# A change to a kernel

A Trainium2 kernel in Tile. Each change is traced through the code before it is run; then its result is given, and at the end why.

## The inputs

From the reference program:

~~~python
D_MODEL = 1024
BATCH = 1
SEQ = 256
DEPTH = 2
N_MIXERS = 2
N_POOL_LAYERS = (DEPTH + 1) // 2
N_ATTN_LAYERS = DEPTH // 2
ALPHA = (2.0 * DEPTH) ** 0.25
BETA = (8.0 * DEPTH) ** -0.25
LN_EPS = 1e-5
POOL_WINDOWS = (2, 4, 8, 16)
N_GROUPS = len(POOL_WINDOWS)
GROUP_W = D_MODEL // N_GROUPS
HEAD_DIM = 64
N_HEADS = D_MODEL // (2 * HEAD_DIM)
V_DIM = 2 * HEAD_DIM
D_ATTN = N_HEADS * V_DIM
Q_BLOCK = 128
NUM_BUCKETS = 32
MAX_EXACT = NUM_BUCKETS // 2
MAX_DISTANCE = 128
D_FF = ((int(math.ceil(8 * D_MODEL / 3)) + 255) // 256) * 256
DEPTH_2 = 1
N_HEADS_A = 8
N_HEADS_B = 8
D_A = N_HEADS_A * HEAD_DIM
D_B = N_HEADS_B * HEAD_DIM
N_IDX_HEADS = 8
IDX_DIM = 64
D_RNN = 512
N_RNN_BLOCKS = 8
RNN_BLOCK = D_RNN // N_RNN_BLOCKS
CONV_WIDTH = 4
LRU_C = 8.0
D_FF_2 = 4 * D_MODEL
MOBA_BLOCK = 256
MOBA_TOPK = 3
DSA_MAX_TOPK = 256
N_BUCKETS = 32
N_BRANCHES = 3
N_ATTN_HEADS = N_HEADS_A + N_HEADS_B
EPS = 1e-6
NEG = -1e30
D_IN = sum(IN_SPLITS)
_drawn_inputs = setup_inputs
def setup_inputs(seed=0):
    out = dict(first_inputs(seed))
    for name, value in second_inputs(seed + 1).items():
        if name != "x":
            out[name + "_2"] = value
    return out
def setup_inputs(seed=0):
    import zlib
    import numpy as np
    out = dict(_drawn_inputs(seed))
    spreads = {}
    factors = {'pool_scale': 4.373, 'subln_g': 5.042, 'b_r_2': 8.0, 'b_i_2': 6.576}
    for name, (base, spread) in spreads.items():
        noise = np.random.default_rng([zlib.crc32(name.encode()), seed]).standard_normal(out[name].shape)
        drawn = base * np.exp(spread * noise) if base else spread * noise
        out[name] = __import__('jax').numpy.asarray(drawn.astype(out[name].dtype))
    for name, factor in factors.items():
        out[name] = (out[name] * factor).astype(out[name].dtype)
    return out
~~~

## The kernel

This version passes the check below. Parts that the changes do not touch are left out, as marked.

~~~python
import math
from contextlib import ExitStack
import numpy as np
import concourse.bass as bass
import concourse.tile as tile
from concourse import mybir
from concourse.masks import make_identity
from concourse._compat import with_exitstack
F32 = mybir.dt.float32
F32R = mybir.dt.float32r
AF = mybir.ActivationFunctionType
ALU = mybir.AluOpType
PSUM = bass.MemoryType.PSUM
P = 128
D = 1024
T = 256
KT = D // P
D_FF = 2816
D_FF_2 = 4096
ALPHA = 4.0 ** 0.25
LN_EPS = 1e-5
EPS = 1e-6
LAMBDA_INIT = 0.8 - 0.6 * math.exp(-0.3)
NEG = -1e30
MARK = -3e38
IDX_SCALE = (8 ** -0.5) * (64 ** -0.5)
GELU_C = math.sqrt(2.0 / math.pi)
WINDOWS = (2, 4, 8, 16)
NREL = 383
W_BUFS = 4
RAW_BUFS = 5
QA, KA, VA, QB, KB, VB, QI, KI, XC, YC, GT = 0, 512, 1024, 1536, 2048, 2560, 3072, 3584, 3656, 4168, 4680
class Stream:
    def __init__(self, nc, pool, units):
        self.nc, self.pool, self.units = nc, pool, units
        self.raw, self.w, self.done = {}, {}, set()
        self.n_dma = self.n_split = self.n_used = 0
    def advance(self, n_dma=None, n_split=None):
        n_dma = 2 * len(self.units) if n_dma is None else n_dma
        n_split = len(self.units) if n_split is None else n_split
        while True:
            if self.n_dma < n_dma and self.n_dma < 2 * self.n_split + RAW_BUFS:
                i = self.n_dma
                src, (n, f) = self.units[i // 2]
                raw = self.pool.tile([P, n // 2, f], F32, tag="raw", name=f"raw{i}", bufs=RAW_BUFS)
# ... lines 46 to 50 left out
            if i < min(self.n_dma // 2, n_split) and (i < W_BUFS or self._free(i)):
                n, f = self.units[i][1]
                wh = self.pool.tile([P, n, f], F32R, tag="wh", name=f"wh{i}", bufs=W_BUFS)
                wl = self.pool.tile([P, n, f], F32R, tag="wl", name=f"wl{i}", bufs=W_BUFS)
                for h in range(2):
                    c = slice(h * (n // 2), (h + 1) * (n // 2))
                    raw = self.raw.pop(2 * i + h)
                    self.nc.scalar.copy(wh[:, c], raw)
                    self.nc.vector.tensor_sub(wl[:, c], raw, wh[:, c].bitcast(F32))
                self.w[i] = (wh, wl)
# ... lines 61 to 63 left out
    def _free(self, i):
        return len(self.done) > i - W_BUFS
    def take(self, n=1):
        out = []
        for _ in range(n):
            i = self.n_used
            assert i in self.w, f"unit {i} not loaded"
            out.append((i,) + self.w[i])
            self.n_used += 1
        return out
    def release(self, *us):
        for u in us:
            self.done.add(u[0])
        self.advance()
class Side:
    def __init__(self):
        self.active = []
    def add(self, gen, delay=0, after=(), first=False):
        self.active.insert(0 if first else len(self.active), [delay, gen, after])
        return gen
    def running(self, gens):
        return any(g in gens for _, g, _ in self.active)
    def tick(self):
        for e in list(self.active):
            if self.running(e[2]):
                continue
            if e[0]:
                e[0] -= 1
            elif next(e[1], self) is self:
                self.active.remove(e)
    def drain(self, *gens):
        while self.active if not gens else self.running(gens):
            self.tick()
@with_exitstack
def model_kernel(ctx: ExitStack, tc: tile.TileContext, a: dict, out: bass.AP, stop=None):
    nc = tc.nc
    sb = ctx.enter_context(tc.tile_pool(name="sb", bufs=1))
    ps = ctx.enter_context(tc.tile_pool(name="ps", bufs=1, space=PSUM))
    dr = ctx.enter_context(tc.tile_pool(name="dr", bufs=1, space=bass.MemoryType.DRAM))
    ctx.enter_context(tc.manual_schedule())
    uid = [0]
    BANKS = {"acc": 4, "mm": 2, "tr": 2}
    BUFS = {"rn": 6, "at": 8, "qk": 6, "gt": 4, "hh": 7, "hl": 7, "sm": 24, "bc": 4}
    def nm(s):
        uid[0] += 1
        return f"{s}_{uid[0]}"
    def bank(tag):
        return ps.tile([P, 512], F32, tag=tag, name=nm(tag), bufs=BANKS[tag])
    def gen(tag="rn", shape=(512,), dt=F32):
        return sb.tile([P] + list(shape), dt, tag=tag, name=nm(tag), bufs=BUFS[tag])
    def small(n):
        return gen("sm", (n,))
    def flat(t_):
        return t_.rearrange("p a b -> p (a b)")
    def pair(b):
        return b.rearrange("p (j c) -> p j c", j=2)
    side = Side()
    xs = [sb.tile([P, D], F32, name=f"x{t}") for t in range(2)]
    x2 = a["x"][0]
    band = [gen("qk", (4, P)) for _ in range(2)]
    tail = gen("qk", (4, 16))[0:16]
    x_tail = [gen("qk")[0:16] for _ in range(2)]
    load = nc.sync.dma_start
    load(xs[0][:, 0:512], x2[0:P, 0:512])
    load(band[0], a["c_band"][:, :, 0:P])
    load(xs[0][:, 512:D], x2[0:P, 512:D])
    def bcast(src, n=D):
        t_ = gen("bc", (n,))
        load(t_, bass.AP(src.tensor, src.offset, [[0, P], [1, n]]))
        return t_
    units = []
    def u_cols(w, c0, n=256):
        units.append((w.rearrange("(k p) f -> p k f", p=P)[:, :, c0:c0 + n], [w.shape[0] // P, n]))
    def u_rows(w, r0):
        units.append((w[r0:r0 + 256].rearrange("(k p) f -> p k f", p=P), [2, D]))
    def u_ffn(mats, down, n_a):
        nch = down.shape[0] // 256
        for c in range(nch):
            for m in mats:
                u_cols(m, c * 256)
            if c == n_a:
                for j in range(n_a):
                    u_rows(down, j * 256)
            elif c > n_a:
                u_rows(down, (c - 1) * 256)
        u_rows(down, (nch - 1) * 256)
# ... lines 150 to 154 left out
        u_cols(a["w_qkv"][0], 1024 + j * 256)
    u_cols(a["w_qkv"][0], 2048 + 768)
    for j in range(4):
        u_rows(a["w_o"][0], j * 256)
    u_ffn([a["w_gate"][1], a["w_up"][1]], a["w_down"][1], 2)
    w_in = a["w_in_2"][0]
    for c0 in (VA, VA + 256, VB, VB + 256):
        u_cols(w_in, c0)
    u_cols(w_in, KI, 72)
    for c0 in (QI, QI + 256, QA, KA, QA + 256, KA + 256, XC, YC, XC + 256, YC + 256, QB, KB, QB + 256, KB + 256):
        u_cols(w_in, c0)
    branches = (a["w_pa_2"][0], a["w_pb_2"][0], a["w_pc_2"][0])
    def u_gate(i, j):
        u_cols(w_in, GT + i * D + j * 256)
    def u_branch(i, j):
        u_cols(branches[i], j * 256)
    for i in (0, 2):
        for j in range(2):
            u_gate(i, j)
            u_branch(i, j)
    u_gate(1, 0)
    u_gate(1, 1)
    for j in range(4):
        if j > 1:
            for i in (0, 2):
                u_gate(i, j)
                u_branch(i, j)
            u_gate(1, j)
        u_branch(1, j)
        if j:
            u_rows(a["w_o_2"][0], (j - 1) * 256)
    u_rows(a["w_o_2"][0], 3 * 256)
    u_ffn([a["w_up_2"][0]], a["w_down_2"][0], 4)
    st = Stream(nc, sb, units)
    pw_raw = [sb.tile([P, 4, 256], F32, tag="raw", name=f"pw{h}", bufs=RAW_BUFS) for h in range(2)]
    pscale = bcast(a["pool_scale"][0])
# ... lines 191 to 194 left out
    load(tail, a["c_band"][112:P, :, P:144])
    for h in range(2):
        load(x_tail[h], x2[112:P, h * 512:(h + 1) * 512])
    ln_gb = bcast(a["ln_mix_g"][0]), bcast(a["ln_mix_b"][0])
    st.advance(3, 0)
    ident = sb.tile([P, P], F32, name="ident")
    make_identity(nc, ident)
    mhalf = sb.tile([P, 1], F32, name="mhalf")
    nc.gpsimd.memset(mhalf, -0.5)
    XTh = sb.tile([P, KT, T], F32R, name="XTh")
    XTl = sb.tile([P, KT, T], F32R, name="XTl")
    def split_from(src, h, l, scale=None):
        if scale is None:
            nc.scalar.copy(h, src)
            nc.vector.tensor_sub(l, src, h.bitcast(F32))
        else:
            nc.scalar.activation(h, src, AF.Copy if isinstance(scale, float) else AF.Identity, scale=scale)
            nc.vector.scalar_tensor_tensor(l, src, scale, h.bitcast(F32), op0=ALU.mult, op1=ALU.subtract)
    def mm3(o, lh, ll, rh, rl, first, last):
        nc.tensor.matmul(o, lhsT=lh, rhs=rh, start=first, stop=False)
        nc.tensor.matmul(o, lhsT=lh, rhs=rl, start=False, stop=False)
        nc.tensor.matmul(o, lhsT=ll, rhs=rh, start=False, stop=last)
    def proj_a(o, t, u):
        _, wh, wl = u
        s = slice(t * P, (t + 1) * P)
        for k in range(KT):
            mm3(o, XTh[:, k, s], XTl[:, k, s], wh[:, k], wl[:, k], k == 0, k == KT - 1)
    def proj_b(u, xT=None, n=256):
        _, wh, wl = u
        b = bank("mm")
        o = pair(b)
        nk = wh.shape[1]
        for j in range((n + P - 1) // P):
            m = min(P, n - j * P)
            c = slice(j * P, j * P + m)
            for k in range(nk):
                x_h, x_l = (XTh[:, k], XTl[:, k]) if xT is None else (xT[k // 2][0][:, k % 2], xT[k // 2][1][:, k % 2])
                mm3(o[:m, j], wh[:, k, c], wl[:, k, c], x_h, x_l, k == 0, k == nk - 1)
            if xT is None or j:
                side.tick()
        return b
    def down(acc, t, parts, first, last, halves=(0, 1)):
        s = slice(t * P, (t + 1) * P)
        for h in halves:
            c = slice(h * 512, (h + 1) * 512)
            for i, ((hh, hl), (_, wh, wl)) in enumerate(parts):
                for k in range(2):
                    mm3(acc[t][h], hh[:, k, s], hl[:, k, s], wh[:, k, c], wl[:, k, c],
                        first and i == 0 and k == 0, last and i == len(parts) - 1 and k == 1)
        if len(halves) == 2:
            side.tick()
    def accs():
        return [[bank("acc") for _ in range(2)] for _ in range(2)]
    def hidden():
        return gen("hh", (2, 256), F32R), gen("hl", (2, 256), F32R)
    def rsqrt(v, eps=None):
        n = v.shape[-1]
        if eps is not None:
            r = small(n)
            nc.vector.tensor_scalar_add(r, v, eps)
            v = r
        r2 = small(n)
        nc.gpsimd.tensor_tensor(r2, v, mhalf.to_broadcast([P, n]) if n > 1 else mhalf, ALU.pow)
        return r2
    HALF = (slice(0, 512), slice(512, 1024))
    def x_transposed(src, t, h):
        b = bank("tr")
        for k in range(4):
            nc.tensor.transpose(b[:, k * P:(k + 1) * P], src[:, k * P:(k + 1) * P], ident)
        s = slice(t * P, (t + 1) * P)
        split_from(b.rearrange("p (k c) -> p k c", k=4), XTh[:, 4 * h:4 * h + 4, s], XTl[:, 4 * h:4 * h + 4, s])
    def residual(t, acc, alpha, sums=None, squares=None):
        x = xs[t]
        for h, c in enumerate(HALF):
            if alpha is None:
                nc.vector.tensor_add(x[:, c], x[:, c], acc[h])
            else:
                nc.vector.scalar_tensor_tensor(x[:, c], x[:, c], alpha, acc[h], op0=ALU.mult, op1=ALU.add,
                                               accum_out=sums[:, h:h + 1])
            if squares is not None:
                square(x[:, c], squares[:, h:h + 1])
    def square(x, acc_col, bias=0.0):
        nc.scalar.activation(gen(), x, AF.Square, bias=bias, scale=1.0 / 32.0, accum_out=acc_col)
    def ln(t, acc, g, b):
# ... lines 279 to 293 left out
    def rms_apply(t, ss, g):
        v = small(1)
        nc.vector.tensor_scalar(v, ss[:, 0:1], ss[:, 1:2], EPS, op0=ALU.add, op1=ALU.add)
        rstd = rsqrt(v)
        y = [gen(), gen()]
        for h, c in enumerate(HALF):
            nc.vector.scalar_tensor_tensor(y[h], xs[t][:, c], rstd, g[:, c], op0=ALU.mult, op1=ALU.mult)
        return y
    def end_ln(t, acc, gb):
        ln(t, acc[t], *gb)
        yield
        for h, c in enumerate(HALF):
            x_transposed(xs[t][:, c], t, h)
    def end_ln_rms(t, acc, gb, g):
        ss = small(2)
        ln(t, acc[t], *gb)
        for h, c in enumerate(HALF):
            square(xs[t][:, c], ss[:, h:h + 1])
        y = rms_apply(t, ss, g)
        yield
        for h in range(2):
            x_transposed(y[h], t, h)
    def end_rms(t, acc, g):
        ss = small(2)
        residual(t, acc[t], None, squares=ss)
        y = rms_apply(t, ss, g)
        yield
        for h in range(2):
            x_transposed(y[h], t, h)
    def end_out(t, acc, g):
        ss = small(2)
        residual(t, acc[t], None, squares=ss)
        y = rms_apply(t, ss, g)
        for h, c in enumerate(HALF):
            nc.sync.dma_start(out[0][t * P:(t + 1) * P, c], y[h])
        yield
# ... lines 330 to 352 left out
        def transposed(mid, cs, t):
            tb = bank("tr")
            for i in range(2 * len(cs)):
                nc.tensor.transpose(tb[:, i * P:(i + 1) * P], mid[:, i * P:(i + 1) * P], ident)
            s = slice(t * P, (t + 1) * P)
            for i, c in enumerate(cs):
                split_from(tb[:, i * 256:(i + 1) * 256].rearrange("p (k c) -> p k c", k=2),
                           hT[c][0][:, :, s], hT[c][1][:, :, s])
# ... lines 361 to 403 left out
        def post_a(b):
            s, m = gen(shape=(256,)), gen(shape=(256,))
            nc.scalar.activation(s, b[:, 0:256], AF.Silu)
            nc.vector.tensor_mul(m, s, b[:, 256:512])
            return m
        def gate_b(b):
            s = gen()
            nc.scalar.activation(s, b, AF.Silu)
            return s
        def post_b(s, b):
            nc.vector.tensor_mul(s, s, b)
            return s
        return ffn(2, D_FF // 256, 2, post_a, gate_b, post_b, end, pending, aside=aside)
    R0 = dr.tile([24, NREL], F32, name="R0")
    Rd = dr.tile([24, P, NREL], F32, name="Rd")
    Rd_ap = Rd[:]
    nlam = sb.tile([P, 1], F32, name="nlam")
    sg = sb.tile([P, 1], F32, name="sg")
# ... lines 422 to 424 left out
    def load_small():
        load(tbl[0:32, 0:8], a["rel_table"])
        load(tbl[0:32, 8:24], a["rel_bias_2"])
        nc.gpsimd.memset(tbl[32:33, :], NEG)
        load(oh, a["c_onehot"])
        lp = a["lam_p"][0]
        load(lamb, bass.AP(lp.tensor, lp.offset, [[0, P], [1, 256]]))
        load(sg, a["subln_g"].rearrange("a v -> v a"))
    def position_bias():
        rb = bank("tr")
        nc.tensor.matmul(rb[:24, :NREL], lhsT=tbl, rhs=oh, start=True, stop=True)
        R = gen("gt", (NREL,))[:24]
# ... lines 437 to 447 left out
    def spread_bias(h0):
        load(Rd[h0:h0 + 4], R0[h0:h0 + 4][:, None, :].to_broadcast([4, P, NREL]))
    def load_bias(h0):
        bt = sb.tile([P, 4, T], F32, tag="bias", name=nm("bias"), bufs=2)
        load(bt, bass.AP(Rd_ap.tensor, Rd_ap.offset + h0 * P * NREL + 127, [[NREL - 1, P], [P * NREL, 4], [1, T]]))
        return bt
    pw = sb.tile([P, 8, 256], F32R, tag="wh", name="pw", bufs=W_BUFS).bitcast(F32)
# ... lines 455 to 478 left out
    def end_pool(t, pb):
        ln(t, pb, *ln_gb)
        yield
        for h, c in enumerate(HALF):
            x_transposed(xs[t][:, c], t, h)
# ... lines 484 to 492 left out
    def dump():
        next(pending, None)
        for t in range(2):
            nc.sync.dma_start(out[0][t * P:(t + 1) * P], xs[t])
# ... lines 497 to 499 left out
    def load_ln(g, b):
        gb1.append((bcast(g), bcast(b)))
    pending = swiglu(lambda t, acc: end_ln(t, acc, gb1[-1]), pending, {
        2: load_small, 3: lambda: load_ln(a["ln_ffn_g"][0], a["ln_ffn_b"][0]), 4: position_bias,
        5: lambda: spread_bias(0), 6: lambda: spread_bias(4)})
    if stop == "ffn0":
        return dump()
    def v_proj(v, n, pending):
        us = st.take(n)
        for t in range(2):
            if t:
                next(pending, None)
            for j0 in range(0, n, 2):
                b = bank("mm")
                js = range(j0, min(j0 + 2, n))
                for j in js:
                    proj_a(b[:, (j - j0) * 256:(j - j0 + 1) * 256], t, us[j])
                    if t:
                        st.release(us[j])
                nc.scalar.copy(v[t][:, j0 * 256:js[-1] * 256 + 256], b[:, 0:256 * len(js)])
    def v_last(v):
        u = st.take()[0]
        b = bank("mm")
        for t in range(2):
            proj_a(b[:, t * 256:(t + 1) * 256], t, u)
            if t:
                for i in range(2):
                    nc.scalar.copy(v[i][:, 768:1024], b[:, i * 256:(i + 1) * 256])
            side.tick()
        st.release(u)
    def proj_t():
        u = st.take()[0]
        b = proj_b(u)
        o = gen("qk", (2, 256))
        nc.scalar.copy(flat(o), b)
        st.release(u)
        return o
    SPAN = (slice(0, P), slice(P, 3 * P))
    def softmax_start(qT, kT, j, bias_of):
        bs = [bank("acc") for _ in range(2)]
        for t in range(2):
            for c in range(2):
                r = slice(c * 64, (c + 1) * 64)
                nc.tensor.matmul(bs[c][:, SPAN[t]], lhsT=qT[r, j, t * P:(t + 1) * P], rhs=kT[r, j, 0:P * (t + 1)],
                                 start=True, stop=True)
        nmx, sm = small(4), small(4)
        s = [gen("at", (384,)), gen("at", (384,))]
        for t in range(2):
            for c in range(2):
                i = 2 * t + c
                nc.vector.tensor_tensor_reduce(s[c][:, SPAN[t]], bs[c][:, SPAN[t]], bias_of(c, t), scale=-0.125,
                                               scalar=3e38, op0=ALU.add, op1=ALU.min, accum_out=nmx[:, i:i + 1])
            for c in range(2):
                i = 2 * t + c
                nc.scalar.activation(s[c][:, SPAN[t]], s[c][:, SPAN[t]], AF.Exp, bias=nmx[:, i:i + 1], scale=-1.0,
                                     accum_out=sm[:, i:i + 1])
        return s, sm
    def transpose3(src):
        tb = bank("tr")
        for k in range(3):
            nc.tensor.transpose(tb[:, k * P:(k + 1) * P], src[:, k * P:(k + 1) * P], ident)
        o = gen("at", (384,))
        nc.scalar.copy(o, tb[:, 0:384])
        return o
    def diff_head(qT, kT, j, head, hT, v, bias):
        (p0, p1), sm = softmax_start(qT, kT, j, lambda c, t: bias[head // 4][:, head % 4, P - t * P:T])
        yield
        rc, nr = small(4), small(2)
        nc.vector.reciprocal(rc, sm)
        nc.vector.tensor_scalar_mul(nr, rc.rearrange("p (t c) -> p c t", c=2)[:, 1], nlam)
        for t in range(2):
            nc.vector.tensor_scalar_mul(p0[:, SPAN[t]], p0[:, SPAN[t]], rc[:, 2 * t:2 * t + 1])
            nc.vector.scalar_tensor_tensor(p0[:, SPAN[t]], p1[:, SPAN[t]], nr[:, t:t + 1], p0[:, SPAN[t]],
                                           op0=ALU.mult, op1=ALU.add)
        yield
        aT = transpose3(p0)
        yield
        ob = bank("acc")
        vc = slice(head * P, (head + 1) * P)
        nc.tensor.matmul(ob[:, 0:P], lhsT=aT[:, 0:P], rhs=v[0][:, vc], start=True, stop=True)
        nc.tensor.matmul(ob[:, P:2 * P], lhsT=aT[:, P:2 * P], rhs=v[0][:, vc], start=True, stop=False)
        nc.tensor.matmul(ob[:, P:2 * P], lhsT=aT[:, 2 * P:3 * P], rhs=v[1][:, vc], start=False, stop=True)
        ss, ms = small(2), small(2)
        o = gen("at", (256,))
        for t in range(2):
            nc.scalar.activation(o[:, t * P:(t + 1) * P], ob[:, t * P:(t + 1) * P], AF.Square, accum_out=ss[:, t:t + 1])
        yield
        nc.vector.tensor_scalar(ms, ss, 1.0 / 128.0, LN_EPS, op0=ALU.mult, op1=ALU.add)
        rstd = rsqrt(ms)
        for t in range(2):
            c = slice(t * P, (t + 1) * P)
            nc.vector.tensor_scalar_mul(o[:, c], ob[:, c], rstd[:, t:t + 1])
        yield
        tb = bank("tr")
        for t in range(2):
            c = slice(t * P, (t + 1) * P)
            nc.tensor.transpose(tb[:, c], o[:, c], ident)
        split_from(tb[:, 0:256], hT[0][:, j], hT[1][:, j], sg)
    bias = [load_bias(0), load_bias(4)]
    v = [gen("bc", (D,)) for _ in range(2)]
    v_proj(v, 3, pending)
    hts = []
    heads = []
    for j in range(4):
        qT, kT = proj_t(), proj_t()
        hts.append(hidden())
        for i in range(2):
            heads.append(side.add(diff_head(qT, kT, i, 2 * j + i, hts[j], v, bias), 2 * i if j < 3 else i))
    v_last(v)
    gb = bcast(a["ln_mix_g"][1]), bcast(a["ln_mix_b"][1])
    parts = list(zip(hts, st.take(4)))
    acc = [[bank("mm"), bank("mm")], None]
    for j in range(2):
        down(acc, 0, parts[j:j + 1], j == 0, False)
    side.drain(*heads[:6])
    down(acc, 0, parts[2:3], False, False)
    side.drain()
    acc[1] = [bank("acc"), bank("acc")]
    down(acc, 1, parts[:1], True, False)
    st.release(parts[0][1])
    pending = finish_layer(acc, lambda t, acc: end_ln(t, acc, gb), parts[3:], parts[1:])
    if stop == "attn":
        return dump()
    cw = sb.tile([P, 4, 4], F32, name="cw")
    par = sb.tile([P, 4, 4], F32, name="par")
    nbri = sb.tile([P, 2, 4], F32, name="nbri")
    sp8 = sb.tile([P, 3, 4], F32, name="sp8")
    def load_rnn():
        def vec4(w):
            return w.rearrange("(c p) -> p c", p=P)
        for i in range(4):
            load(cw[:, i], vec4(a["conv_w_2"][0, i]))
        for i, n_ in enumerate(("conv_b_2", "b_r_2", "b_i_2", "lru_lambda_2")):
            load(par[:, i], vec4(a[n_][0]))
    def rnn_params():
        nc.vector.tensor_scalar_mul(nbri, par[:, 1:3], -1.0)
        lam = par[:, 3]
        nl, ab, e, z, z2, ser = (small(4) for _ in range(6))
        nc.vector.tensor_scalar_mul(nl, lam, -1.0)
        nc.vector.tensor_tensor(ab, lam, nl, ALU.min)
        nc.scalar.activation(e, ab, AF.Exp)
        nc.vector.tensor_scalar_add(z, e, 2.0)
        nc.vector.reciprocal(z, z)
        nc.vector.tensor_mul(z, z, e)
        nc.vector.tensor_mul(z2, z, z)
        nc.vector.tensor_scalar(ser, z2, 1.0 / 17.0, 1.0 / 15.0, op0=ALU.mult, op1=ALU.add)
        for d in (13, 11, 9, 7, 5, 3, 1):
            nc.vector.tensor_mul(ser, ser, z2)
            nc.vector.tensor_scalar_add(ser, ser, 1.0 / d)
        nc.vector.tensor_mul(ser, ser, z)
        nc.vector.tensor_scalar(nl, nl, 0.0, None, op0=ALU.max)
        nc.vector.scalar_tensor_tensor(sp8[:, 0], ser, 2.0, nl, op0=ALU.mult, op1=ALU.add)
        nc.vector.tensor_scalar_mul(sp8[:, 1], sp8[:, 0], -8.0)
        nc.vector.tensor_scalar_mul(sp8[:, 2], sp8[:, 0], -16.0)
        nc.vector.tensor_scalar_mul(sp8[:, 0], sp8[:, 0], 8.0)
    rg = []
    pending = swiglu(lambda t, acc: end_ln_rms(t, acc, gb1[-1], rg[0]), pending, {
        2: load_rnn, 3: lambda: load_ln(a["ln_ffn_g"][1], a["ln_ffn_b"][1]),
        4: lambda: rg.append(bcast(a["norm_mix_g_2"][0])), 5: lambda: spread_bias(8), 6: lambda: spread_bias(12),
        7: lambda: spread_bias(16), 8: lambda: spread_bias(20), 9: rnn_params})
    if stop == "ffn1":
        return dump()
    bias_a = [load_bias(8), load_bias(12)]
    v = [gen("bc", (D,)) for _ in range(2)]
    v_proj(v, 4, pending)
    wri = gen("bc", (2, 4, P))
    nc.gpsimd.memset(wri, 0.0)
    for i, n_ in enumerate(("w_r_2", "w_i_2")):
        w = a[n_][0].rearrange("(c two) p d -> two p c d", two=2)
        for q in range(2):
            load(wri[q * 64:(q + 1) * 64, i, :, q * 64:(q + 1) * 64], w[q])
    u = st.take()[0]
    kb_ = proj_b(u, n=72)
    kwT = gen("at", (T,))
    kiT = gen("at", (T,))
    nc.scalar.copy(kwT[:72], kb_[:72, 0:T])
    nc.scalar.copy(kiT[0:64], kb_[:64, 0:T])
    load(kiT[64:128], kwT[0:64])
    st.release(u)
    qiT = [proj_t(), proj_t()]
    wi = sb.tile([P, 2, 8], F32, name="wi")
    wks = [sb.tile([P, P * (t + 1)], F32, name=f"wk{t}") for t in range(2)]
    def indexer():
        tb = bank("tr")
        for t in range(2):
            nc.tensor.transpose(tb[:, t * P:t * P + 72], kwT[:72, t * P:(t + 1) * P], ident[:72, :72])
        for t in range(2):
            nc.vector.tensor_copy(wi[:, t], tb[:, t * P + 64:t * P + 72])
        yield
        for t in range(2):
            nk = P * (t + 1)
            sc = gen("at", (T,))[:, 0:nk]
            for hp in range(4):
                sv = [bank("acc")[:, 0:nk] for _ in range(2)]
                rl = [gen("at", (T,))[:, 0:nk] for _ in range(2)]
                qv = qiT[hp // 2]
                for c in range(2):
                    r = slice(c * 64, (c + 1) * 64)
                    nc.tensor.matmul(sv[c], lhsT=qv[r, hp % 2, t * P:(t + 1) * P], rhs=kiT[r, 0:nk],
                                     start=True, stop=True)
                for c in range(2):
                    nc.scalar.activation(rl[c], sv[c], AF.Relu)
                    w = wi[:, t, 2 * hp + c:2 * hp + c + 1]
                    if hp == 0 and c == 0:
                        nc.vector.tensor_scalar_mul(sc, rl[c], w)
                    else:
                        nc.vector.scalar_tensor_tensor(sc, rl[c], w, sc, op0=ALU.mult, op1=ALU.add)
                if hp % 2:
                    yield
            nc.vector.tensor_scalar_mul(sc, sc, IDX_SCALE)
            nc.gpsimd.affine_select(wks[t], sc, pattern=[[-1, nk]], compare_op=ALU.is_ge, fill=NEG, base=t * P,
                                    channel_multiplier=1)
    bias0 = []
    bias_b = {}
    def select_keys():
        for t in range(2):
            wk = wks[t]
            for r in range(8):
                m8 = small(8)
                nc.vector.max(m8, wk)
                nc.vector.match_replace(wk, m8, wk, MARK)
                if r % 4 == 3 or (t and r % 2):
                    yield
            nc.vector.tensor_scalar(wk, wk, MARK, 8.0 * NEG, op0=ALU.not_equal, op1=ALU.mult)
    def mask_bias(j):
        bias_b[j] = load_bias(16 + 4 * j)
        if not j:
            bias0.append(gen("bc", (8, P)))
        yield
        yield
        nc.vector.tensor_tensor(bias0[0][:, 4 * j:4 * j + 4], bias_b[j][:, :, P:T],
                                wks[0][:, None, :].to_broadcast([P, 4, P]), ALU.add)
        yield
        nc.vector.tensor_tensor(bias_b[j], bias_b[j], wks[1][:, None, :].to_broadcast([P, 4, T]), ALU.add)
    ycT = [hidden(), hidden()]
    def recurrent(j, xr, y):
        xc, rg_, ig, tt, av = (gen(shape=(2, T)) for _ in range(5))
        for i in range(2):
            c = 2 * j + i
            xp = xr[:, i]
            nc.vector.tensor_scalar(xc[:, i], xp, cw[:, 3, c:c + 1], par[:, 0, c:c + 1], op0=ALU.mult, op1=ALU.add)
            for w in range(1, 4):
                nc.vector.scalar_tensor_tensor(xc[:, i, w:], xp[:, :T - w], cw[:, 3 - w, c:c + 1], xc[:, i, w:],
                                               op0=ALU.mult, op1=ALU.add)
            yield
        gbk = [bank("tr"), bank("tr")]
        for gi, dst in enumerate((rg_, ig)):
            for i in range(2):
                c = 2 * j + i
                nc.tensor.matmul(gbk[gi][:, i * T:(i + 1) * T], lhsT=wri[:, gi, c], rhs=xc[:, i], start=True, stop=True)
                nc.scalar.activation(dst[:, i], gbk[gi][:, i * T:(i + 1) * T], AF.Exp, bias=nbri[:, gi, c:c + 1],
                                     scale=-1.0)
        yield
        for dst in (rg_, ig):
            nc.vector.tensor_scalar(dst, dst, 1.0, 1e18, op0=ALU.add, op1=ALU.min)
        nc.vector.tensor_mul(tt, rg_, ig)
        nc.vector.reciprocal(tt[:, 0], tt[:, 0])
        yield
        nc.vector.reciprocal(tt[:, 1], tt[:, 1])
        nc.vector.tensor_mul(av, tt, rg_)
        yield
        nc.vector.tensor_mul(rg_, tt, ig)
        nc.vector.tensor_mul(ig, av, xc)
        for i in range(2):
            c = 2 * j + i
            nc.scalar.activation(tt[:, i], rg_[:, i], AF.Tanh, scale=sp8[:, 0, c:c + 1])
            nc.scalar.activation(av[:, i], rg_[:, i], AF.Exp, scale=sp8[:, 1, c:c + 1])
            nc.scalar.activation(xc[:, i], rg_[:, i], AF.Exp, scale=sp8[:, 2, c:c + 1])
        yield
        nc.vector.scalar_tensor_tensor(tt, xc, 1.0, tt, op0=ALU.add, op1=ALU.mult)
        nc.vector.tensor_scalar_max(tt, tt, 1e-30)
        nc.scalar.activation(tt, tt, AF.Sqrt)
        y2 = xc
        nc.vector.tensor_mul(y2, y, y)
        yield
        nc.vector.tensor_mul(ig, ig, tt)
        hs = rg_
        for i in range(2):
            nc.vector.tensor_tensor_scan(hs[:, i], av[:, i], ig[:, i], 0.0, ALU.mult, ALU.add)
        yield
        nc.vector.tensor_scalar(y2, y2, 0.044715, 1.0, op0=ALU.mult, op1=ALU.add)
        nc.vector.tensor_mul(y2, y2, y)
        nc.scalar.activation(y2, y2, AF.Tanh, scale=GELU_C)
        yield
        nc.vector.scalar_tensor_tensor(y, y2, 1.0, y, op0=ALU.add, op1=ALU.mult)
        nc.vector.tensor_mul(y, y, hs)
        split_from(y, *ycT[j], 0.5)
    def head_pair(qT, kT, j, pr, b0, b1, v0, yT):
        p, sm = softmax_start(qT, kT, j, lambda c, t: (b0, b1)[t](2 * pr + c))
        yield
        rc = small(4)
        nc.vector.reciprocal(rc, sm)
        for t in range(2):
            for c in range(2):
                nc.vector.tensor_scalar_mul(p[c][:, SPAN[t]], p[c][:, SPAN[t]], rc[:, 2 * t + c:2 * t + c + 1])
        yield
        yield
        pT = [transpose3(p[c]) for c in range(2)]
        yield
        yield
        ob = bank("acc")
        for k in range(2):
            for c in range(2):
                r = slice(c * 64, (c + 1) * 64)
                vc = slice(v0 + (2 * pr + c) * 64, v0 + (2 * pr + c + 1) * 64)
                q = slice(k * P, T)
                nc.tensor.matmul(ob[r, q], lhsT=v[k][:, vc], rhs=pT[c][:, (0, T)[k]:(T, 384)[k]],
                                 start=k == 0, stop=k == 1, skip_group_check=True)
        split_from(ob[:, 0:T], yT[0][:, pr % 2], yT[1][:, pr % 2])
    yaT = [hidden(), hidden()]
    ybT = []
    ind = side.add(indexer())
    ma, d = [], []
    def heads_of(pairs, j, qT, kT, b0, b1, v0, yT, after=()):
        for i in range(2):
            g = head_pair(qT, kT, i, 2 * j + i, b0, b1, v0, yT)
            pairs.append(side.add(g, 0 if j else 3 * i, pairs[i:i + 1] if j else after, True))
    def moba(j):
        heads_of(ma, j, proj_t(), proj_t(), lambda h: bias_a[j][:, h % 4, P:T], lambda h: bias_a[j][:, h % 4], 0, yaT[j])
    def dsa(j, after):
        heads_of(d, j, proj_t(), proj_t(), lambda h: bias0[0][:, h], lambda h: bias_b[j][:, h % 4], 512, ybT[j], after)
    moba(0)
    sel = side.add(select_keys(), after=[ind])
    moba(1)
    xr, y = proj_t(), proj_t()
    rec = side.add(recurrent(0, xr, y), after=[sel])
    xr, y = proj_t(), proj_t()
    side.add(recurrent(1, xr, y), after=[rec])
    masks = [side.add(mask_bias(j), after=[sel] + ma[2 * j:2 * j + 2], first=True) for j in range(2)]
    ybT.extend((hidden(), hidden()))
    dsa(0, masks[:1])
    dsa(1, ())
    def gate():
        u = st.take()[0]
        b = proj_b(u)
        g = gen("gt")
        nc.scalar.activation(g, b, AF.Tanh, scale=0.5)
        st.release(u)
        return g
    def branch(g, yT):
        u = st.take()[0]
        b = proj_b(u, yT)
        nc.vector.scalar_tensor_tensor(g, g, 1.0, b, op0=ALU.add, op1=ALU.mult)
        st.release(u)
    m = []
    for j in range(2):
        g = gate()
        branch(g, yaT)
        m.append(g)
    for j in range(2):
        g = gate()
        branch(g, ycT)
        nc.vector.tensor_add(m[j], m[j], g)
    gbs = [gate(), gate()]
    side.drain()
    rg2 = bcast(a["norm_mlp_g_2"][0])
    acc = None
    prev = None
    late = []
    for j in range(4):
        if j < 2:
            mj, g = m[j], gbs[j]
        else:
            mj = gate()
            branch(mj, yaT)
            g = gate()
            branch(g, ycT)
            nc.vector.tensor_add(mj, mj, g)
            g = gate()
        branch(g, ybT)
        nc.vector.tensor_add(mj, mj, g)
        if acc is None:
            acc = accs()
        if j:
            u = st.take()[0]
            down(acc, 0, [(prev, u)], j == 1, False)
            if j == 3:
                late.append((prev, u))
            else:
                down(acc, 1, [(prev, u)], j == 1, False)
                st.release(u)
        prev = hidden()
        split_from(mj, flat(prev[0]), flat(prev[1]), 0.5)
    late.append((prev, st.take()[0]))
    pending = finish_layer(acc, lambda t, acc: end_rms(t, acc, rg2), late[-1:], late)
    if stop == "mix":
        return dump()
    rg3 = []
    def post(b):
        s = gen()
        nc.scalar.activation(s, b, AF.Relu)
        nc.vector.tensor_mul(s, s, b)
        return s
    ffn(1, D_FF_2 // 256, 4, post, post, None, lambda t, acc: end_out(t, acc, rg3[0]), pending,
        aside={5: lambda: rg3.append(bcast(a["final_norm_g_2"]))})
_INS = ['x', 'pool_w', 'pool_scale', 'w_qkv', 'w_o', 'lam_p', 'subln_g', 'rel_table', 'w_gate', 'w_up', 'w_down',
        'ln_mix_g', 'ln_mix_b', 'ln_ffn_g', 'ln_ffn_b', 'rel_bias_2', 'norm_mix_g_2', 'w_in_2', 'conv_w_2',
# ... lines 897 to 900 left out
    tt = np.arange(T)
    for g, win in enumerate(WINDOWS):
        cnt = np.minimum(tt + 1, win)
        src, dst = tt[:, None], tt[None, :]
# ... lines 905 to 918 left out
def build(inputs, stop=None):
    import concourse.bacc as _bacc
    nc = _bacc.Bacc("TRN2", target_bir_lowering=False, num_devices=1)
    arrays, args = {}, {}
    for name, v in [(n, inputs[n]) for n in _INS] + list(_constants().items()):
        v = np.ascontiguousarray(v)
        arrays[f"in_{name}_dram"] = v
        args[name] = nc.dram_tensor(f"in_{name}_dram", v.shape, mybir.dt.from_np(v.dtype), kind="ExternalInput").ap()
    out = nc.dram_tensor("out_0_dram", (1, T, D), F32, kind="ExternalOutput").ap()
    with tile.TileContext(nc) as tc:
        model_kernel(tc, args, out, stop)
    return nc, arrays
def kernel(**inputs):
    from concourse.bass_utils import run_bass_kernel_spmd as _run
    nc, arrays = build(inputs)
    r = _run(nc, [arrays], core_ids=[0])
    return r.results[0]["out_0_dram"]
~~~

## The check

Each version is built for the chip and then run in the instruction-level simulator with its race detector on. The run must end, and the outputs must be finite and agree with the reference within bounds. A version can fail by a data race, a semaphore race, a deadlock, NaN or inf, wrong values, a read of memory that it has not written, or a refusal by the build. The simulator fills memory that was never written with NaN and refuses most reads of bytes that still belong to an earlier tile. Tile gives a tile its slot at its first write; tiles of one tag take their slots in the order in which the code first writes them, while other ready work may be reordered; a deadlock over slots is found when the kernel is built.

## Change 1, to the kernel above

~~~diff
--- before.py
+++ after.py
@@ -103,7 +103,7 @@
     ctx.enter_context(tc.manual_schedule())
     uid = [0]
     BANKS = {"acc": 4, "mm": 2, "tr": 2}
-    BUFS = {"rn": 6, "at": 8, "qk": 6, "gt": 4, "hh": 7, "hl": 7, "sm": 24, "bc": 4}
+    BUFS = {"rn": 8, "at": 6, "qk": 6, "gt": 4, "hh": 7, "hl": 7, "sm": 14, "bc": 4}
     def nm(s):
         uid[0] += 1
         return f"{s}_{uid[0]}"
@@ -161,7 +161,7 @@
     for c0 in (VA, VA + 256, VB, VB + 256):
         u_cols(w_in, c0)
     u_cols(w_in, KI, 72)
-    for c0 in (QI, QI + 256, QA, KA, QA + 256, KA + 256, XC, YC, XC + 256, YC + 256, QB, KB, QB + 256, KB + 256):
+    for c0 in (QI, QI + 256, QA, KA, QA + 256, KA + 256, XC, XC + 256, YC, YC + 256, QB, KB, QB + 256, KB + 256):
         u_cols(w_in, c0)
     branches = (a["w_pa_2"][0], a["w_pb_2"][0], a["w_pc_2"][0])
     def u_gate(i, j):
@@ -171,9 +171,10 @@
     for i in (0, 2):
         for j in range(2):
             u_gate(i, j)
+        for j in range(2):
             u_branch(i, j)
-    u_gate(1, 0)
-    u_gate(1, 1)
+    for j in range(2):
+        u_gate(1, j)
     for j in range(4):
         if j > 1:
             for i in (0, 2):
@@ -201,6 +202,10 @@
     make_identity(nc, ident)
     mhalf = sb.tile([P, 1], F32, name="mhalf")
     nc.gpsimd.memset(mhalf, -0.5)
+    one = sb.tile([P, 1], F32, name="one")
+    nc.gpsimd.memset(one, 1.0)
+    tiny = sb.tile([P, 1], F32, name="tiny")
+    nc.gpsimd.memset(tiny, 1e-30)
     XTh = sb.tile([P, KT, T], F32R, name="XTh")
     XTl = sb.tile([P, KT, T], F32R, name="XTl")
     def split_from(src, h, l, scale=None):
@@ -535,7 +540,7 @@
         st.release(u)
         return o
     SPAN = (slice(0, P), slice(P, 3 * P))
-    def softmax_start(qT, kT, j, bias_of):
+    def softmax(qT, kT, j, bias_of, out):
         bs = [bank("acc") for _ in range(2)]
         for t in range(2):
             for c in range(2):
@@ -549,11 +554,14 @@
                 i = 2 * t + c
                 nc.vector.tensor_tensor_reduce(s[c][:, SPAN[t]], bs[c][:, SPAN[t]], bias_of(c, t), scale=-0.125,
                                                scalar=3e38, op0=ALU.add, op1=ALU.min, accum_out=nmx[:, i:i + 1])
+        yield
+        for t in range(2):
             for c in range(2):
                 i = 2 * t + c
                 nc.scalar.activation(s[c][:, SPAN[t]], s[c][:, SPAN[t]], AF.Exp, bias=nmx[:, i:i + 1], scale=-1.0,
                                      accum_out=sm[:, i:i + 1])
-        return s, sm
+        out.extend((s, sm))
+        yield
     def transpose3(src):
         tb = bank("tr")
         for k in range(3):
@@ -562,8 +570,9 @@
         nc.scalar.copy(o, tb[:, 0:384])
         return o
     def diff_head(qT, kT, j, head, hT, v, bias):
-        (p0, p1), sm = softmax_start(qT, kT, j, lambda c, t: bias[head // 4][:, head % 4, P - t * P:T])
-        yield
+        sx = []
+        yield from softmax(qT, kT, j, lambda c, t: bias[head // 4][:, head % 4, P - t * P:T], sx)
+        (p0, p1), sm = sx
         rc, nr = small(4), small(2)
         nc.vector.reciprocal(rc, sm)
         nc.vector.tensor_scalar_mul(nr, rc.rearrange("p (t c) -> p c t", c=2)[:, 1], nlam)
@@ -622,7 +631,6 @@
         return dump()
     cw = sb.tile([P, 4, 4], F32, name="cw")
     par = sb.tile([P, 4, 4], F32, name="par")
-    nbri = sb.tile([P, 2, 4], F32, name="nbri")
     sp8 = sb.tile([P, 3, 4], F32, name="sp8")
     def load_rnn():
         def vec4(w):
@@ -632,7 +640,6 @@
         for i, n_ in enumerate(("conv_b_2", "b_r_2", "b_i_2", "lru_lambda_2")):
             load(par[:, i], vec4(a[n_][0]))
     def rnn_params():
-        nc.vector.tensor_scalar_mul(nbri, par[:, 1:3], -1.0)
         lam = par[:, 3]
         nl, ab, e, z, z2, ser = (small(4) for _ in range(6))
         nc.vector.tensor_scalar_mul(nl, lam, -1.0)
@@ -718,7 +725,7 @@
                 m8 = small(8)
                 nc.vector.max(m8, wk)
                 nc.vector.match_replace(wk, m8, wk, MARK)
-                if r % 4 == 3 or (t and r % 2):
+                if t or r % 2:
                     yield
             nc.vector.tensor_scalar(wk, wk, MARK, 8.0 * NEG, op0=ALU.not_equal, op1=ALU.mult)
     def mask_bias(j):
@@ -732,70 +739,81 @@
         yield
         nc.vector.tensor_tensor(bias_b[j], bias_b[j], wks[1][:, None, :].to_broadcast([P, 4, T]), ALU.add)
     ycT = [hidden(), hidden()]
-    def recurrent(j, xr, y):
-        xc, rg_, ig, tt, av = (gen(shape=(2, T)) for _ in range(5))
-        for i in range(2):
-            c = 2 * j + i
-            xp = xr[:, i]
-            nc.vector.tensor_scalar(xc[:, i], xp, cw[:, 3, c:c + 1], par[:, 0, c:c + 1], op0=ALU.mult, op1=ALU.add)
-            for w in range(1, 4):
-                nc.vector.scalar_tensor_tensor(xc[:, i, w:], xp[:, :T - w], cw[:, 3 - w, c:c + 1], xc[:, i, w:],
-                                               op0=ALU.mult, op1=ALU.add)
-            yield
-        gbk = [bank("tr"), bank("tr")]
-        for gi, dst in enumerate((rg_, ig)):
+    def recurrent(xr, y):
+        xc, r, u, (tt0, a0) = ([gen(shape=(2, T)) for _ in range(2)] for _ in range(4))
+        for j in range(2):
             for i in range(2):
                 c = 2 * j + i
-                nc.tensor.matmul(gbk[gi][:, i * T:(i + 1) * T], lhsT=wri[:, gi, c], rhs=xc[:, i], start=True, stop=True)
-                nc.scalar.activation(dst[:, i], gbk[gi][:, i * T:(i + 1) * T], AF.Exp, bias=nbri[:, gi, c:c + 1],
-                                     scale=-1.0)
-        yield
-        for dst in (rg_, ig):
-            nc.vector.tensor_scalar(dst, dst, 1.0, 1e18, op0=ALU.add, op1=ALU.min)
-        nc.vector.tensor_mul(tt, rg_, ig)
-        nc.vector.reciprocal(tt[:, 0], tt[:, 0])
-        yield
-        nc.vector.reciprocal(tt[:, 1], tt[:, 1])
-        nc.vector.tensor_mul(av, tt, rg_)
-        yield
-        nc.vector.tensor_mul(rg_, tt, ig)
-        nc.vector.tensor_mul(ig, av, xc)
-        for i in range(2):
-            c = 2 * j + i
-            nc.scalar.activation(tt[:, i], rg_[:, i], AF.Tanh, scale=sp8[:, 0, c:c + 1])
-            nc.scalar.activation(av[:, i], rg_[:, i], AF.Exp, scale=sp8[:, 1, c:c + 1])
-            nc.scalar.activation(xc[:, i], rg_[:, i], AF.Exp, scale=sp8[:, 2, c:c + 1])
-        yield
-        nc.vector.scalar_tensor_tensor(tt, xc, 1.0, tt, op0=ALU.add, op1=ALU.mult)
-        nc.vector.tensor_scalar_max(tt, tt, 1e-30)
-        nc.scalar.activation(tt, tt, AF.Sqrt)
-        y2 = xc
-        nc.vector.tensor_mul(y2, y, y)
-        yield
-        nc.vector.tensor_mul(ig, ig, tt)
-        hs = rg_
-        for i in range(2):
-            nc.vector.tensor_tensor_scan(hs[:, i], av[:, i], ig[:, i], 0.0, ALU.mult, ALU.add)
-        yield
-        nc.vector.tensor_scalar(y2, y2, 0.044715, 1.0, op0=ALU.mult, op1=ALU.add)
-        nc.vector.tensor_mul(y2, y2, y)
-        nc.scalar.activation(y2, y2, AF.Tanh, scale=GELU_C)
-        yield
-        nc.vector.scalar_tensor_tensor(y, y2, 1.0, y, op0=ALU.add, op1=ALU.mult)
-        nc.vector.tensor_mul(y, y, hs)
-        split_from(y, *ycT[j], 0.5)
+                nc.scalar.activation(xc[j][:, i], xr[j][:, i], AF.Identity, bias=par[:, 0, c:c + 1],
+                                     scale=cw[:, 3, c:c + 1])
+        yield
+        for j in range(2):
+            for i in range(2):
+                c = 2 * j + i
+                for w in range(1, 4):
+                    nc.vector.scalar_tensor_tensor(xc[j][:, i, w:], xr[j][:, i, :T - w], cw[:, 3 - w, c:c + 1],
+                                                   xc[j][:, i, w:], op0=ALU.mult, op1=ALU.add)
+                yield
+        yield
+        for j in range(2):
+            for gi, dst in enumerate((r[j], u[j])):
+                b = bank("tr")
+                for i in range(2):
+                    c = 2 * j + i
+                    nc.tensor.matmul(b[:, i * T:(i + 1) * T], lhsT=wri[:, gi, c], rhs=xc[j][:, i], start=True,
+                                     stop=True)
+                    nc.scalar.activation(dst[:, i], b[:, i * T:(i + 1) * T], AF.Sigmoid, bias=par[:, 1 + gi, c:c + 1])
+                yield
+        for j in range(2):
+            nc.vector.tensor_mul(u[j], u[j], xc[j])
+        av = [a0, r[0]]
+        th, e2 = [tt0, xc[0]], xc
+        for j in range(2):
+            for i in range(2):
+                c = 2 * j + i
+                z = r[j][:, i]
+                nc.scalar.activation(e2[j][:, i], z, AF.Exp, scale=sp8[:, 2, c:c + 1])
+                nc.scalar.activation(th[j][:, i], z, AF.Tanh, scale=sp8[:, 0, c:c + 1])
+                nc.scalar.activation(av[j][:, i], z, AF.Exp, scale=sp8[:, 1, c:c + 1])
+                yield
+            nc.vector.scalar_tensor_tensor(th[j], e2[j], 1.0, th[j], op0=ALU.add, op1=ALU.mult)
+        y2 = [xc[1], r[1]]
+        for j in range(2):
+            nc.scalar.activation(y2[j], y[j], AF.Square)
+            nc.scalar.activation(y2[j], y2[j], AF.Identity, scale=0.044715, bias=one)
+        yield
+        for j in range(2):
+            nc.vector.tensor_mul(y2[j], y2[j], y[j])
+        for j in range(2):
+            nc.scalar.activation(th[j], th[j], AF.Sqrt, bias=tiny)
+        yield
+        for j in range(2):
+            nc.vector.tensor_mul(u[j], u[j], th[j])
+            nc.scalar.activation(y2[j], y2[j], AF.Tanh, scale=GELU_C)
+        for j in range(2):
+            for i in range(2):
+                nc.vector.tensor_tensor_scan(th[j][:, i], av[j][:, i], u[j][:, i], 0.0, ALU.mult, ALU.add)
+        yield
+        for j in range(2):
+            nc.vector.scalar_tensor_tensor(y[j], y2[j], 1.0, y[j], op0=ALU.add, op1=ALU.mult)
+            nc.vector.tensor_mul(y[j], y[j], th[j])
+        yield
+        for j in range(2):
+            nc.scalar.activation(ycT[j][0], y[j], AF.Copy, scale=0.5)
+        yield
+        for j in range(2):
+            nc.vector.scalar_tensor_tensor(ycT[j][1], y[j], 0.5, ycT[j][0].bitcast(F32), op0=ALU.mult, op1=ALU.subtract)
     def head_pair(qT, kT, j, pr, b0, b1, v0, yT):
-        p, sm = softmax_start(qT, kT, j, lambda c, t: (b0, b1)[t](2 * pr + c))
-        yield
+        sx = []
+        yield from softmax(qT, kT, j, lambda c, t: (b0, b1)[t](2 * pr + c), sx)
+        p, sm = sx
         rc = small(4)
         nc.vector.reciprocal(rc, sm)
         for t in range(2):
             for c in range(2):
                 nc.vector.tensor_scalar_mul(p[c][:, SPAN[t]], p[c][:, SPAN[t]], rc[:, 2 * t + c:2 * t + c + 1])
         yield
-        yield
         pT = [transpose3(p[c]) for c in range(2)]
-        yield
         yield
         ob = bank("acc")
         for k in range(2):
@@ -805,7 +823,10 @@
                 q = slice(k * P, T)
                 nc.tensor.matmul(ob[r, q], lhsT=v[k][:, vc], rhs=pT[c][:, (0, T)[k]:(T, 384)[k]],
                                  start=k == 0, stop=k == 1, skip_group_check=True)
-        split_from(ob[:, 0:T], yT[0][:, pr % 2], yT[1][:, pr % 2])
+        h, l = yT[0][:, pr % 2], yT[1][:, pr % 2]
+        nc.scalar.copy(h, ob[:, 0:T])
+        yield
+        nc.vector.tensor_sub(l, ob[:, 0:T], h.bitcast(F32))
     yaT = [hidden(), hidden()]
     ybT = []
     ind = side.add(indexer())
@@ -813,7 +834,7 @@
     def heads_of(pairs, j, qT, kT, b0, b1, v0, yT, after=()):
         for i in range(2):
             g = head_pair(qT, kT, i, 2 * j + i, b0, b1, v0, yT)
-            pairs.append(side.add(g, 0 if j else 3 * i, pairs[i:i + 1] if j else after, True))
+            pairs.append(side.add(g, 2 if j else 4 * i, pairs[i:i + 1] if j else after, True))
     def moba(j):
         heads_of(ma, j, proj_t(), proj_t(), lambda h: bias_a[j][:, h % 4, P:T], lambda h: bias_a[j][:, h % 4], 0, yaT[j])
     def dsa(j, after):
@@ -821,10 +842,9 @@
     moba(0)
     sel = side.add(select_keys(), after=[ind])
     moba(1)
-    xr, y = proj_t(), proj_t()
-    rec = side.add(recurrent(0, xr, y), after=[sel])
-    xr, y = proj_t(), proj_t()
-    side.add(recurrent(1, xr, y), after=[rec])
+    xr = proj_t(), proj_t()
+    y = proj_t(), proj_t()
+    side.add(recurrent(xr, y))
     masks = [side.add(mask_bias(j), after=[sel] + ma[2 * j:2 * j + 2], first=True) for j in range(2)]
     ybT.extend((hidden(), hidden()))
     dsa(0, masks[:1])
@@ -841,15 +861,13 @@
         b = proj_b(u, yT)
         nc.vector.scalar_tensor_tensor(g, g, 1.0, b, op0=ALU.add, op1=ALU.mult)
         st.release(u)
-    m = []
+    m = [gate(), gate()]
     for j in range(2):
-        g = gate()
-        branch(g, yaT)
-        m.append(g)
+        branch(m[j], yaT)
+    gcs = [gate(), gate()]
     for j in range(2):
-        g = gate()
-        branch(g, ycT)
-        nc.vector.tensor_add(m[j], m[j], g)
+        branch(gcs[j], ycT)
+        nc.vector.tensor_add(m[j], m[j], gcs[j])
     gbs = [gate(), gate()]
     side.drain()
     rg2 = bcast(a["norm_mlp_g_2"][0])
~~~

### Trace

1. The hunks, in order.
- `BUFS`: "rn" 6→8, "at" 8→6, "sm" 24→14.
- Units: XC, XC+256, YC, YC+256; for i in (0, 2), two gates, then two branches.
- New `[P, 1]` tiles `one`, `tiny`, set by GpSimd memset.
- `softmax` becomes a generator; one more yield between the reductions and the Exp ("acc", "at", "sm").
- `diff_head` uses it.
- `nbri` and its write are removed.
- `select_keys` yields more often.
- `recurrent` handles both halves: eight "rn" tiles, "tr" banks, Sigmoid, writes `ycT` last.
- `head_pair`: other yields; the split of `ob` spans a yield.
- Delays `2 if j else 4 * i`.
- `recurrent` is added once, without `after`.
- `m`, `gcs`: gates first, then branches ("gt").

2. Do units and takes match? `xr = proj_t(), proj_t()` takes XC, XC+256 and `y` takes YC, YC+256. `m = [gate(), gate()]` with two `branch(m[j], yaT)` takes gate, gate, branch, branch for i=0; `gcs` does so for i=2; `gbs` takes `u_gate(1, j)`. They agree.

3. Space. "rn" grows 2×2048 B, "at" shrinks 2×1536 B, "sm" shrinks. Growth is about 1 KiB; the total cannot be formed from the printed lines.

4. `diff_head` with six "at" slots. It now needs 7 ticks: D1 scores (2 tiles), D2 Exp, D3 combine (`p1` dies), D4 `aT` (`p0` dies), D5 `o` (`aT` dies), D6, D7 (`o` dies). `proj_t` ticks twice, so head h starts at tick 5+2h up to h=6 (17), and head 7 at 18.
- Tick 17: h3 ends, h4 holds 1, h5 1, h6 2: four.
- Tick 18: h4 1, h5 2 then 1, h6 2, h7 2: six.
- Tick 19: h4 frees first, h5 takes `o`: six, then five.
The peak equals the slots, and each new tile finds one freed by work issued earlier. "acc" peaks at three (one `ob`, two `bs`). `down(acc, 0, parts[j:j + 1], ...)` starts after tick 18, and head 3 ends at 17. `v_last` copies columns 768:1024 before tick 18, and head 6 reads them at 21. "sm" has at most four heads with two or three live tiles each, under 14; `rnn_params` takes six. `ffn` and `finish_layer` are partly left out.

5. The tick clock of the second mixer, counted from `ind = side.add(indexer())`. `proj_b` ticks under `if xT is None or j`: twice for `proj_t` and `gate`, once for `branch`.
- `moba(0)` 1–4, `moba(1)` 5–8, `xr` 9–12, `y` 13–16.
- `dsa(0)` 17–20, `dsa(1)` 21–24.
- `m` gates 25–28, branches on `yaT` 29 and 30.
- `gcs` gates 31–34; the first `branch(gcs[0], ycT)` issues all its matmuls before tick 35.

6. The heads on that clock. `head_pair` takes six ticks. `indexer` runs 1–6; `select_keys` has 4+8 yields and runs 6–18. `ma[0]` 5–10, `ma[1]` 9–14, `ma[2]` 13–18, `ma[3]` 17–22, so `yaT` is complete before its read after tick 28. `mask_bias(0)` runs 19–22, `mask_bias(1)` 23–26. `d[0]` 23–28, `d[1]` 27–32, `d[2]` 31–36, `d[3]` 35–40; `d[2]` reads `bias_b[1]` five ticks after its last write. `ybT` is read after `side.drain()`. For "at", tick 5 holds `kiT`, `sc`, two `s` and two `rl`: six. Later two heads overlap, with at most five tiles.

7. "qk" with six slots. After tick 16: the q and k of `moba(1)`, two `xr`, two `y`: six. `ma[3]` reads that q and k last at 17; the `dsa(0)` tiles are written after 18 and 20. The convolution reads `xr[0]` through 19 and `xr[1]` through 21; the `dsa(1)` tiles come after 22 and 24. No write waits on a later read.

8. Aliases in `recurrent`. Eight tiles fill the eight "rn" slots, and no other printed "rn" user runs before the drain.
- `u[j] *= xc[j]` precedes the overwrite of `xc` as `e2`.
- j=0: `e2[0]=xc[0]`, `th[0]=tt0`, `av[0]=a0`; `th[0] = (e2+1)*th` ends the use of `xc[0]` and `r[0]` is no longer read.
- j=1: `th[1]=xc[0]`, `av[1]=r[0]`, `e2[1]=xc[1]`, source `r[1]`: all distinct.
- `y2 = [xc[1], r[1]]` is written after `th[1]` is formed.
Sigmoid with bias `par[:, 1 + gi]` equals the old 1/(1+exp(−x−b)). The Tanh argument is 8·softplus·r ≥ 0, so Sqrt with bias `tiny` sees a positive value. `one` and `tiny` are written at the start. Each bank is read by ScalarE after its matmul; the Trainium skill page "PSUM — Partial Sum Buffer" warns of same-bank access by two engines, and Tile serialises such pairs within a tile. The arithmetic holds.

9. When does `recurrent` write `ycT`? It is added after tick 16 with no delay.
- 17: Identity activations.
- 18–21: four convolution yields; 22: the bare `yield`.
- 23–26: four gate banks.
- 27–30: four Exp/Tanh groups.
- 31: `th[1]`, Square. 32: Sqrt. 33: scans. 34: `y[j]` products.
- 35: `nc.scalar.activation(ycT[j][0], y[j], AF.Copy, scale=0.5)`.
- 36: `scalar_tensor_tensor(ycT[j][1], ...)`.
Nineteen yields mean twenty `next` calls, and step 5 gives only eighteen ticks (17–34) before the reader. `branch(gcs[0], ycT)` calls `proj_b(u, yT)`, whose `mm3(..., x_h, x_l, ...)` reads `xT[k // 2][0]` and `xT[k // 2][1]`, that is all four `ycT` tiles, for both j before its single tick 35. No drain stands between: `side.drain()` comes after `gbs`. The only writers of `ycT` are the two lines at ticks 35 and 36. The second branch is issued after tick 35 and still precedes the write of the low halves at 36. Tile derives dependencies from the order of issue, so these matmuls are traced as reads with no earlier write, and the later writes are ordered behind them. The matmuls read tiles that nothing has written.

10. The remainder. In `head_pair`, `ob` is held one tick longer; with two `bs` banks of the overlapping head that makes three of four "acc" banks. "gt" holds two `m` and two `gcs`; the `tensor_add(m[j], m[j], gcs[j])` frees slots for `gbs`. "hh"/"hl" hold six of seven until `prev` takes the seventh.

11. Weighing. The slot cut of "at" reaches its limit in steps 4 and 6, and "qk" its own in step 7, but each closes, so a deadlock is the lesser risk. The fault of step 9 is fixed by the issue order and occurs on every schedule: `branch(gcs[0], ycT)` reads `ycT` one to two ticks before its first write. The builder might object to a tile read before it has a slot, which the printed lines do not settle. The expected first failure is a read of memory never written or still holding an earlier "hh"/"hl" tile.

Verdict before the run: it reads memory that it has not written, or goes out of bounds (chance of passing: 4 in 100).

### Result

The version read memory that it had not written, or went out of bounds.

~~~text
RuntimeError: Attempt to read data for sbuf tensor hh_472_5889 (id: 724) accessed memory that's potentially conflicting with
  - hh_400_4939 (line 113, id: 600)
~~~

## Trying a fix

Step 9 found it: `branch(gcs[0], ycT)` reads `ycT` before ticks 35 and 36. By that step, `hh_472_5889` (id 724) is likely a high half of `ycT`; `hh_400_4939` (line 113, id 600) is the earlier tile on those bytes. Draining `recurrent` first supplies both halves.

~~~diff
--- before.py
+++ after.py
@@ -845,5 +845,5 @@
     xr = proj_t(), proj_t()
     y = proj_t(), proj_t()
-    side.add(recurrent(xr, y))
+    rec = side.add(recurrent(xr, y))
     masks = [side.add(mask_bias(j), after=[sel] + ma[2 * j:2 * j + 2], first=True) for j in range(2)]
     ybT.extend((hidden(), hidden()))
@@ -866,4 +866,5 @@
         branch(m[j], yaT)
     gcs = [gate(), gate()]
+    side.drain(rec)
     for j in range(2):
         branch(gcs[j], ycT)
~~~

The drain runs ticks 35 and 36 before either `ycT` branch, so all four tiles are written first. The heads advance on the same ticks relative to `recurrent`, leaving the counts of "at", "acc" and "tr" unchanged, and no tile is added. `yaT` is complete at 22 and `ybT` is read after the full drain. The remaining risk is a hidden value error in the rewritten gates or an overlap in left-out lines, which seems small. Chance of passing: 88 in 100.

The patched version passed the check.

The pass confirms that draining `recurrent` before the `ycT` branches closes the fault; the patched version was not run on a chip. This is a cure: both halves are now issued ahead of their reads. It gives up the interleaving of ticks 35 and 36 with the branch projections, and keeps the rest of the change, whose other hunks no run tested alone.

## Why change 1 failed

The deciding rule comes from the check: a tile gets its slot at its first write, and most reads of bytes that still belong to an earlier tile are refused, these matmuls' among them. A read must therefore be issued after that write.

The passing kernel had no drain there either. Its two `recurrent` generators had nine yields and took ten calls each, at ticks 13–22 and 22–31 on the clock of step 5. Its first `branch(g, ycT)` was issued after tick 32, so both had finished.

A chip would likely be harmed too (not run): the matmuls would multiply stale bytes into `gcs` and `m`.

The trace in hindsight. The forecast was right, by the real cause. Step 9 decided it, and its count holds. The message settles the doubt of step 11: the build accepted the early read. Steps 3 and 4 rested partly on left-out lines (`ffn`, `finish_layer`); the patched version passed with the slot counts of the change.

To carry over. When a change adds yields to a generator that `side.tick()` advances, or moves its consumer earlier, count the `next` calls up to its last write against the ticks before the first read, and look for a `side.drain` between them.
